# A change to a kernel

A Trainium2 kernel in Tile for eight cores. Each change is traced through the code before it is run; then its result is given, and at the end why.

## The inputs

From the reference program:

~~~python
D_MODEL = 1024
BATCH = 1
SEQ = 2048
DEPTH = 1
CHUNK = 64
NORM_EPS = 1e-6
ATT_HEADS = 8
ATT_HEAD_DIM = 64
ATT_WIDTH = ATT_HEADS * ATT_HEAD_DIM
LEFT_CHUNKS = 8
BAND_CHUNKS = LEFT_CHUNKS + 1
MAX_REL_DIST = 256
N_REL = 2 * MAX_REL_DIST + 1
MLSTM_HEADS = 4
MLSTM_HEAD_DIM = 128
MLSTM_WIDTH = MLSTM_HEADS * MLSTM_HEAD_DIM
CONV_WIDTH = 4
D_FF = 4 * D_MODEL
IN_SIZES = (ATT_WIDTH, ATT_WIDTH, ATT_WIDTH,
            MLSTM_WIDTH, MLSTM_WIDTH, MLSTM_WIDTH, MLSTM_WIDTH,
            MLSTM_HEADS, MLSTM_HEADS,
            D_MODEL, D_MODEL)
D_IN = 3 * ATT_WIDTH + 4 * MLSTM_WIDTH + 2 * MLSTM_HEADS + 2 * D_MODEL
kernel_name = "hybrid_gated_chunkattn_mlstm_block"
_drawn_inputs = setup_float32
def setup_float32(seed: int = 0) -> dict:
    key = jax.random.key(0)
    ks = jax.random.split(key, 16)
    f32 = jnp.float32
    nrm = lambda k, shape, scale: jax.random.normal(k, shape, f32) * scale
    return {
        "x": nrm(ks[0], (BATCH, SEQ, D_MODEL), 1.0),
        "mix_norm_g": 1.0 + nrm(ks[1], (DEPTH, D_MODEL), 0.02),
        "w_in": nrm(ks[2], (DEPTH, D_MODEL, D_IN), D_MODEL ** -0.5),
        "conv_w": nrm(ks[3], (DEPTH, CONV_WIDTH, 2 * MLSTM_WIDTH), CONV_WIDTH ** -0.5),
        "conv_b": nrm(ks[4], (DEPTH, 2 * MLSTM_WIDTH), 0.01),
        "b_igate": nrm(ks[5], (DEPTH, MLSTM_HEADS), 0.1),
        "b_fgate": 3.0 + 3.0 * jax.random.uniform(ks[6], (DEPTH, MLSTM_HEADS), f32),
        "rel_bias": nrm(ks[7], (DEPTH, ATT_HEADS, N_REL), 0.2),
        "mh_norm_g": 1.0 + nrm(ks[8], (DEPTH, MLSTM_WIDTH), 0.02),
        "w_att_proj": nrm(ks[9], (DEPTH, ATT_WIDTH, D_MODEL), ATT_WIDTH ** -0.5),
        "w_mlstm_proj": nrm(ks[10], (DEPTH, MLSTM_WIDTH, D_MODEL), MLSTM_WIDTH ** -0.5),
        "w_out": nrm(ks[11], (DEPTH, D_MODEL, D_MODEL), D_MODEL ** -0.5),
        "ffn_norm_g": 1.0 + nrm(ks[12], (DEPTH, D_MODEL), 0.02),
        "w_up": nrm(ks[13], (DEPTH, D_MODEL, D_FF), D_MODEL ** -0.5),
        "w_down": nrm(ks[14], (DEPTH, D_FF, D_MODEL), D_FF ** -0.5),
        "final_norm_g": 1.0 + nrm(ks[15], (D_MODEL,), 0.02),
    }
def setup_float32(seed=0):
    import zlib
    import numpy as np
    out = dict(_drawn_inputs(seed))
    spreads = {}
    factors = {'mix_norm_g': 4.739,
     'conv_b': 64.0,
     'b_igate': 200.0,
     'rel_bias': 6.763,
     'mh_norm_g': 78.421,
     'ffn_norm_g': 11.096,
     'final_norm_g': 22.894}
    for name, (base, spread) in spreads.items():
        noise = np.random.default_rng([zlib.crc32(name.encode()), seed]).standard_normal(out[name].shape)
        drawn = base * np.exp(spread * noise) if base else spread * noise
        out[name] = __import__('jax').numpy.asarray(drawn.astype(out[name].dtype))
    for name, factor in factors.items():
        out[name] = (out[name] * factor).astype(out[name].dtype)
    return out
def setup_inputs():
    return {k: jnp.asarray(v).astype(jnp.bfloat16) for k, v in setup_float32(0).items()}
~~~

## The kernel

This version passes the check below. Parts that the changes do not touch are left out, as marked.

~~~python
import math
import numpy as np
import concourse.bass as bass
from concourse import mybir
from concourse.libnrt import CoreAddress
from concourse.replica_groups import get_dma_mask_from_physical, logical_to_physical_core_id
F32 = mybir.dt.float32
BF16 = mybir.dt.bfloat16
ACT = mybir.ActivationFunctionType
ALU = mybir.AluOpType
AX = mybir.AxisListType
ENG = mybir.EngineType
GROUPS = [list(range(8))]
# ... lines 14 to 20 stand in the diff
    dst = logical_to_physical_core_id(l - l % 8 + rank, arm.node_id_4)
    a = CoreAddress.from_physical(dst)
    mask = get_dma_mask_from_physical(src, dst)
    return dict(pid=a.pnc, routing_id=a.rid, dma_engine_mask=mask), bin(mask).count("1")
def arrivals(arm, rank):
    l = arm.logical
    dst = logical_to_physical_core_id(l, arm.node_id_4)
    src = logical_to_physical_core_id(l - l % 8 + rank, arm.node_id_4)
    return bin(get_dma_mask_from_physical(src, dst)).count("1")
def kernel(tc, ins, outs):
    nc = tc.nc
    pools = []
    def open_pool(cm):
        p = cm.__enter__()
        pools.append(cm)
        return p
    def close_pool():
        pools.pop().__exit__(None, None, None)
# ... lines 39 to 46 stand in the diff
    dram = open_pool(tc.tile_pool(name="dram", bufs=1, space=bass.MemoryType.DRAM))
    mid = open_pool(tc.sbuf_pool(name="mid", bufs=1))
    work = open_pool(tc.sbuf_pool(name="work", bufs=2))
    rt = np.zeros((8, 24), np.float32)
    for r in range(8):
        rt[r, 0:8] = [0.0 if q < r else NEG for q in range(8)]
        rt[r, 8:16] = [1.0 if q < r else 0.0 for q in range(8)]
        rt[r, 16] = 0.0 if r == 0 else 1.0
        rt[r, 17] = NEG if r < 2 else 0.0
        rt[r, 18] = NEG if r < 1 else 0.0
    rtab = nc.inline_tensor(rt, name="rank_mask")
    ct = np.zeros((P, 4, P), np.float32)
    ct[:, 0, :] = np.eye(P)
    ct[:, 1, :] = np.eye(P)[::-1]
# ... lines 61 to 124 stand in the diff
    nc.vector.tensor_copy(out=idb[:], in_=idf)
    lnsc = math.log(1.0 / math.sqrt(128.0))
# ... lines 127 to 133 stand in the diff
    xn = mid.tile([P, 2, 1024], BF16, name="xn", tag="Q")
    xnT = act.tile([P, 8, 260], BF16, name="xnT")
    parT = const.tile([P, 60], F32, name="parT")
    jks = mid.tile([P, 2, 1032], BF16, name="jks", tag="N")
# ... lines 138 to 148 stand in the diff
            nc.tensor.transpose(tp[:, k, :], xn[:, i, k * P:(k + 1) * P], idb[:])
        o = slice(3 + i * P, 3 + (i + 1) * P)
# ... lines 151 to 167 stand in the diff
                             start=(k == 0), stop=(k == 7))
        return ps
    def tokM(wt, i, ps):
        for k in range(8):
# ... lines 172 to 184 stand in the diff
    nc.gpsimd.tensor_copy(out=gbc[:], in_=gbr[:])
    parh = const.tile([P, 40], F32, name="parh")
    nc.gpsimd.tensor_scalar(out=parh[:], in0=parT[:, 8:48], scalar1=0.5, scalar2=None, op0=ALU.mult)
# ... lines 188 to 209 stand in the diff
    av(0)
    for f in range(4):
        ps = featT(wk, f, 256, 3, mm())
        nc.vector.tensor_copy(out=kvs[:, f * 256:(f + 1) * 256], in_=ps[:, 0:256])
    av(1)
    band(0)
    band(1)
    for arm in tc.SwitchCoreId([ENG.Pool]):
        r = arm.logical % 8
        for d in (1, 2):
            rt_, _ = route(arm, (r + d) % 8)
            cc_kv.remote_dma(halo[:, 2 - d, :], kvs[:], remote_sem=cc_kv.sems[d - 1], **rt_)
        for d in (1, 2):
            cc_kv.wait_inc(cc_kv.sems[d - 1], arrivals(arm, (r - d) % 8), acquire=[halo[:, 2 - d, :]])
    kv_cm.__exit__(None, None, None)
    stall = mid.tile([P, 8, 532], BF16, name="stall")
    st_cm = tc.collective(replica_groups=GROUPS, shared_outs=[stall[:]], sems=1, stream="st")
    cc_st = st_cm.__enter__()
# ... lines 228 to 235 stand in the diff
    fr = mid.tile([4, 256], F32, name="fr")
# ... lines 237 to 259 stand in the diff
    conv = []
    def u_conv(wt, f, F):
        ps = featT(wt, f, 259, 0, mm())
        nc.scalar.copy(out=raw[:, F, 0:259], in_=ps[:, 0:259])
        cv = work.tile([P, 256], F32, name="cv", tag="cv", bufs=4)
        def center():
            nc.scalar.activation(out=cv[:], in_=ps[:, 3:259], func=ACT.Identity, scale=cwh[:, 3, F:F + 1], bias=cbh[:, F:F + 1])
        t0 = work.tile([P, 2, 256], F32, name="t0", tag="t0", bufs=3)
        for j in range(2):
            nc.gpsimd.tensor_tensor(out=t0[:, j, :], in0=raw[:, F, j:j + 256], in1=cwh[:, j, F:F + 1].to_broadcast([P, 256]), op=ALU.mult)
        nc.gpsimd.tensor_tensor(out=t0[:, 0, :], in0=t0[:, 0, :], in1=t0[:, 1, :], op=ALU.add)
        def taps():
            nc.vector.scalar_tensor_tensor(out=cv[:], in0=raw[:, F, 2:258], scalar=cwh[:, 2, F:F + 1], in1=cv[:],
                                           op0=ALU.mult, op1=ALU.add)
# ... lines 274 to 281 left out
    def half_tok(wt, i, c):
        ps = mm()
        for k in range(8):
            nc.tensor.matmul(ps[:, 0:256], lhsT=xnT[:, k, 3 + i * P:3 + (i + 1) * P], rhs=wt[:, k, c * 256:(c + 1) * 256],
                             start=(k == 0), stop=(k == 7))
        return ps
    def u_mv(i, c):
        ps = half_tok(wmv, i, c)
        nc.scalar.copy(out=v1[:, i, 2 * c:2 * c + 2, 0:128], in_=ps[:, 0:256].rearrange("p (h d) -> p h d", h=2))
    def u_mo(i, c):
        ps = half_tok(wmo, i, c)
        sl = so[:, i, c * 256:(c + 1) * 256]
        nc.scalar.activation(out=sl, in_=ps[:, 0:256], func=ACT.Tanh, scale=0.5)
        later.append(lambda: nc.vector.tensor_scalar(out=sl, in0=sl, scalar1=1.0, scalar2=None, op0=ALU.add))
    gw = {}
    def u_gate(b, f):
        if f % 4 == 0:
# ... lines 299 to 319 stand in the diff
        t = st_[p]
        s_t, mx = t["s"][hh], t["mx"]
        nc.vector.tensor_tensor_reduce(out=s_t[:, 0:640], in0=s_t[:, 0:640], in1=bq[i][:, 2 * f + hh, :], scale=1.0, scalar=-3.0e38,
                                       op0=ALU.add, op1=ALU.max, accum_out=mx[:, 0, hh:hh + 1])
        nc.vector.tensor_scalar(out=mx[:, 1, hh:hh + 1], in0=mx[:, 0, hh:hh + 1], scalar1=-1.0, scalar2=None, op0=ALU.mult)
    def a_exp(p, hh):
        t = st_[p]
        s_t, mx = t["s"][hh], t["mx"]
        pe = work.tile([P, 640], BF16, name="pe", tag="pe", bufs=4)
        nc.scalar.activation(out=pe[:], in_=s_t[:, 0:640], func=ACT.Exp, bias=mx[:, 1, hh:hh + 1], accum_out=mx[:, 2, hh:hh + 1])
        t["pe"][hh] = pe
    def a_tr(p, hh):
        t = st_[p]
        pt = ps1.tile([P, 5, P], BF16, name="pt", tag="pt", bufs=1)
        for n in range(5):
            nc.tensor.transpose(pt[:, n, :], t["pe"][hh][:, n * P:(n + 1) * P], idb[:])
        t["pt"] = pt
# ... lines 337 to 343 stand in the diff
        t["pT"][hh] = pT
    def a_pv(p):
        i, f = divmod(p, 4)
        t = st_.pop(p)
        mx = t["mx"]
        o_t = mm("o")
        for hh in range(2):
            h = 2 * f + hh
            for n in range(5):
                g = n + i
                b, half = (halo[:, g // 2, :], g % 2) if g < 4 else (kvs[:, :], g - 4)
                vv = b[:, 1024 + half * 512 + h * 64:1024 + half * 512 + (h + 1) * 64]
                nc.tensor.matmul(o_t[:, hh * 64:(hh + 1) * 64], lhsT=t["pT"][hh][:, n, :], rhs=vv, start=(n == 0), stop=(n == 4))
        nc.vector.reciprocal(out=mx[:, 3, :], in_=mx[:, 2, :])
        nc.vector.tensor_tensor(out=on[i][:, f * P:(f + 1) * P].rearrange("p (a d) -> p a d", a=2),
                                in0=o_t[:, 0:P].rearrange("p (a d) -> p a d", a=2),
                                in1=mx[:, 3, :].unsqueeze(2).to_broadcast([P, 2, 64]), op=ALU.mult)
    def att_out(i):
        at = mm("at")
        for f in range(4):
            nc.tensor.matmul(at[:, f * P:(f + 1) * P], lhsT=on[i][:, f * P:(f + 1) * P], rhs=jb[:], start=True, stop=True)
        nc.scalar.copy(out=attT[:, :, i * P:(i + 1) * P], in_=at[:].rearrange("p (f t) -> p f t", f=4))
    def conv_turn():
        todo = conv[:]
        conv.clear()
        for taps, silu in todo:
            taps()
        for taps, silu in todo:
            silu()
# ... lines 373 to 379 stand in the diff
        a_tr(p, 0)
        if n < 8:
# ... lines 382 to 407 stand in the diff
    nbm = mid.tile([P, 4, 2, P], F32, name="nbm")
    col = const.tile([P, 2, 3, 4], F32, name="col")
    acol = const.tile([P, 2, 4], F32, name="acol")
    wcol = const.tile([P, 2, 4], F32, name="wcol")
    def gate_scan():
        nc.vector.scalar_tensor_tensor(out=fr[:], in0=fr[:], scalar=0.0, in1=ab[:], op0=ALU.min, op1=ALU.subtract)
        nc.vector.tensor_tensor_scan(out=R[:, 2, :], data0=onesr[:], data1=fr[:], initial=0.0, op0=ALU.mult, op1=ALU.add)
        nc.vector.tensor_sub(out=R[:, 0, :], in0=gs[0:4, :], in1=R[:, 2, :])
        nc.vector.tensor_tensor_scan(out=R[:, 1, :], data0=onesr[:], data1=R[:, 0, :], initial=-3.0e38, op0=ALU.mult, op1=ALU.max)
        nc.vector.tensor_scalar(out=R[:, 3, :], in0=R[:, 1, :], scalar1=-1.0, scalar2=None, op0=ALU.mult)
        gd = dram.tile([4, 512], F32, name="gd")
        nc.sync.dma_start(out=gd[:], in_=R[:, 2:4, :].rearrange("p a b -> p (a b)"))
        gda = gd[:]
        nc.sync.dma_start(out=nbB[:], in_=bass.AP(tensor=gda.tensor, offset=gda.offset + 256, ap=[[0, P], [512, 4], [1, 256]]))
        nc.sync.dma_start(out=ends[:].rearrange("p h a -> p (h a)"), in_=bass.AP(tensor=gda.tensor, offset=gda.offset + 255, ap=[[0, P], [256, 8]]))
    jb = const.tile([P, P], BF16, name="jb")
# ... lines 424 to 444 left out
    def state_k():
        for i in range(2):
            nc.vector.tensor_tensor(out=wv1[:, i, :, :], in0=v1[:, i, :, :],
                                    in1=wcol[:, i, :].unsqueeze(2).to_broadcast([P, 4, 129]), op=ALU.mult)
            tpk = mm("tpk", BF16)
            for h in range(4):
                nc.tensor.transpose(tpk[:, h * P:(h + 1) * P], qc[:, 4 + h, i * P:(i + 1) * P], idb[:])
            nc.scalar.copy(out=kM[:, i, :], in_=tpk[:, 0:512])
    def state_send():
        for hp in range(2):
            ps = mm()
            for hh in range(2):
                h = hp * 2 + hh
                for i in range(2):
                    nc.tensor.matmul(ps[:, hh * 129:(hh + 1) * 129], lhsT=kM[:, i, h * P:(h + 1) * P], rhs=wv1[:, i, h, :],
                                     start=(i == 0), stop=(i == 1))
            nc.vector.tensor_copy(out=stt_[:, hp * 258:(hp + 1) * 258], in_=ps[:, 0:258])
        inc = cc_st.remote_dma_broadcast_einops(stall[:], stt_[:], remote_sem=cc_st.sems[0], repeat="R p f -> S p R f")
        cc_st.wait_inc(cc_st.sems[0], inc, acquire=[stall[:]])
        st_cm.__exit__(None, None, None)
# ... lines 465 to 469 left out
    def combine():
# ... lines 471 to 495 left out
    def combine_high():
        nc.scalar.activation(out=wr[:, 0:7, :], in_=wr[:, 0:7, :], func=ACT.Exp)
        nc.scalar.activation(out=tsc[:], in_=tsc[:], func=ACT.Exp, scale=-1.0)
        g = nc.gpsimd
        for r in range(7):
            src = stall[:, r, 258:516].rearrange("p (h c) -> p h c", h=2)
            wb = wr[:, r, 2:4].unsqueeze(2).to_broadcast([P, 2, 129])
            g.tensor_tensor(out=cab[:, 1 if r else 0, 2:4, :], in0=src, in1=wb, op=ALU.mult)
            if r:
                g.tensor_tensor(out=cin[:, 2:4, :] if r == 6 else cab[:, 0, 2:4, :], in0=cab[:, 0, 2:4, :], in1=cab[:, 1, 2:4, :], op=ALU.add)
    def combine_low():
        for h in range(2):
            c = cab[:, 0, h, :]
            nc.vector.tensor_scalar(out=c, in0=stall[:, 0, h * 129:(h + 1) * 129], scalar1=wr[:, 0, h:h + 1], scalar2=None, op0=ALU.mult)
            for r in range(1, 7):
                nc.vector.scalar_tensor_tensor(out=cin[:, h, :] if r == 6 else c, in0=stall[:, r, h * 129:(h + 1) * 129],
                                               scalar=wr[:, r, h:h + 1], in1=c, op0=ALU.mult, op1=ALU.add)
    def mlstm_intra(h):
        dd = work.tile([P, 3, P], BF16, name="dd", tag="dd")
        nc.scalar.activation(out=dd[:, 0, :], in_=nbm[:, h, 0, :], func=ACT.Exp, bias=acol[:, 0, h:h + 1])
        nc.scalar.activation(out=dd[:, 1, :], in_=nbB[:, h, P:2 * P], func=ACT.Exp, bias=acol[:, 0, h:h + 1])
        nc.scalar.activation(out=dd[:, 2, :], in_=nbm[:, h, 1, :], func=ACT.Exp, bias=acol[:, 1, h:h + 1])
# ... lines 518 to 524 stand in the diff
            nc.tensor.matmul(nm_[:, 0:129], lhsT=pm[:, 0, :], rhs=v1[:, 0, h, :], start=True, stop=True)
            nc.tensor.matmul(nm_[:, 129:258], lhsT=pm[:, 1, :], rhs=v1[:, 0, h, :], start=True, stop=False)
            nc.tensor.matmul(nm_[:, 129:258], lhsT=pm[:, 2, :], rhs=v1[:, 1, h, :], start=False, stop=True)
# ... lines 528 to 534 stand in the diff
    def mlstm_inter(i):
        for hp in range(2):
            ps = mm("qc_")
            for hh in range(2):
                h = hp * 2 + hh
                nc.tensor.matmul(ps[:, hh * 129:(hh + 1) * 129], lhsT=qc[:, h, i * P:(i + 1) * P], rhs=cin[:, h, :], start=True, stop=True)
            for hh in range(2):
                h = hp * 2 + hh
                nc.vector.scalar_tensor_tensor(out=hs[:, i, h, :], in0=ps[:, hh * 129:(hh + 1) * 129], scalar=tsc[:, 0, i, h:h + 1],
                                               in1=numl[:, i, h, :], op0=ALU.mult, op1=ALU.add)
                jk = work.tile([P, P], BF16, name="jk2", tag="jk2")
                nc.scalar.activation(out=jk[:], in_=hs[:, i, h, 0:128], func=ACT.Square, accum_out=dn[:, 0, i, h:h + 1])
    def mlstm_norm(i):
        hso = work.tile([P, 512], F32, name="hso", tag="hso", bufs=1)
# ... lines 549 to 555 left out
        nc.vector.tensor_scalar(out=d0, in0=d0, scalar1=1.0 / 128, scalar2=1e-6, op0=ALU.mult, op1=ALU.add)
        rsqrt(dn[:, 2, i, :], d0, 4)
# ... lines 558 to 561 left out
            nc.vector.tensor_scalar(out=ml[:, i, h * P:(h + 1) * P], in0=hso[:, h * P:(h + 1) * P], scalar1=dn[:, 3, i, h:h + 1],
                                    scalar2=None, op0=ALU.mult)
    def mlstm_tr(i):
        tpm = mm("tpm", BF16)
        for h in range(4):
# ... lines 567 to 636 stand in the diff
    close_pool()
    close_pool()
    late = open_pool(tc.sbuf_pool(name="late", bufs=1))
    wlate = open_pool(tc.sbuf_pool(name="wlate", bufs=7))
    work = open_pool(tc.sbuf_pool(name="work3", bufs=2))
    ps3 = open_pool(tc.psum_pool(name="ps3", bufs=1))
    wsrc[0] = wlate
    def m3(nm="m3", dt=F32):
        return ps3.tile([P, 512 if dt == F32 else 1024], dt, name=nm, tag="m3", bufs=5)
# ... lines 646 to 656 stand in the diff
    x2T = late.tile([P, 8, 256], BF16, name="x2T")
    s2 = const.tile([P, 2], F32, name="s2")
    def wout(i, c):
        ps = m3()
        for k in range(8):
            nc.tensor.matmul(ps[:], lhsT=yT[:, k, i * P:(i + 1) * P], rhs=wo[k // 4][:, k % 4, c * 512:(c + 1) * 512],
                             start=(k == 0), stop=(k == 7))
        sl = slice(c * 512, (c + 1) * 512)
        nc.vector.scalar_tensor_tensor(out=x2b[:, i, sl], in0=ps[:], scalar=0.5, in1=xt[:, i, sl], op0=ALU.mult, op1=ALU.add)
        nc.vector.scalar_tensor_tensor(out=x2[:, i, sl], in0=ps[:], scalar=0.5, in1=xt[:, i, sl], op0=ALU.mult, op1=ALU.add)
    def x2_transpose(i, c):
        tp = m3("tp", BF16)[:, 0:512].rearrange("p (k t) -> p k t", k=4)
        for k in range(4):
            nc.tensor.transpose(tp[:, k, :], x2b[:, i, c * 512 + k * P:c * 512 + (k + 1) * P], idb[:])
        nc.vector.tensor_tensor(out=x2T[:, c * 4:(c + 1) * 4, i * P:(i + 1) * P], in0=tp,
                                in1=fgT[:, c * 4:(c + 1) * 4].unsqueeze(2).to_broadcast([P, 4, P]), op=ALU.mult)
# ... lines 673 to 680 left out
    def up(wt, j, f, t0, t1):
        ps = m3()
# ... lines 683 to 711 left out
        wsrc[0] = wlate if j < 5 else wpool
# ... lines 713 to 726 left out
    def send(j, src, n, stores):
        dst = late.tile([P, 8, n], BF16, name=f"oall{j}")
        with tc.collective(replica_groups=GROUPS, shared_outs=[dst[:]], sems=1, stream=f"o{j}") as cc:
            for arm in tc.SwitchCoreId([ENG.Pool]):
                r = arm.logical % 8
                if r:
                    rt_, _ = route(arm, 0)
                    cc.remote_dma(dst[:, r, :], src, remote_sem=cc.sems[0], **rt_)
# ... lines 735 to 794 left out
~~~

## The check

Each version is built for the chip and then run in the instruction-level simulator with its race detector on. The run must end, and the outputs must be finite and agree with the reference within bounds. A version can fail by a data race, a semaphore race, a deadlock, NaN or inf, wrong values, a read of memory that it has not written, or a refusal by the build. The simulator fills memory that was never written with NaN and refuses most reads of bytes that still belong to an earlier tile. Tile gives a tile its slot at its first write; tiles of one tag take their slots in the order in which the code first writes them, while other ready work may be reordered; a deadlock over slots is found when the kernel is built. The race detector takes semaphore waits and drains, with what follows from them, as order. Queue order serves between TensorE's matmuls and transposes, except in the row-tile case below; on another engine it does not order a compute instruction's write after an earlier compute instruction's read, whatever the distance. It also counts as data races, when nothing orders them, two engines on one PSUM bank and 32-partition quadrant, reads included; two matmuls from different row tiles of one tiling mode into one bank and quadrant; and two Pool instructions in which different Q7 cores both read or both write the same 16 partitions, the cores being counted from each operand's start partition. A wait on an engine's compute instruction covers its earlier compute instructions. Most reads of SBUF or PSUM bytes last written under another tensor's name are refused, padding included.

## Change 1, to the kernel above

~~~diff
--- before.py
+++ after.py
@@ -14,7 +14,7 @@
 NEG = -1.0e30
 P = 128
 def input_shard_spec():
-    return {}
+    return {"x": (None, ("core_a", "core_b", "hbm"), None)}
 def route(arm, rank):
     l = arm.logical
     src = logical_to_physical_core_id(l, arm.node_id_4)
@@ -39,8 +39,6 @@
     x_d = ins["x"]
     wi = ins["w_in"][0, :, :]
     out_d = outs[0]
-    pid = nc.partition_id()
-    spid = nc.sync.partition_id()
     const = open_pool(tc.sbuf_pool(name="const", bufs=1))
     act = open_pool(tc.sbuf_pool(name="act", bufs=1))
     wpool = open_pool(tc.sbuf_pool(name="wpool", bufs=4))
@@ -61,64 +59,88 @@
     ct[:, 2, :] = np.where(np.arange(P)[None, :] >= np.arange(P)[:, None], 0.0, NEG)
     ct[:, 3, :] = (np.arange(P)[None, :] % 64 == np.arange(P)[:, None] % 64) / 1024.0
     ctt = nc.inline_tensor(ct.reshape(P, 4 * P), name="consts")
+    idt = nc.inline_tensor(np.eye(P).astype(np.float32), name="ident")
     regA = tc.manual_schedule()
     regA.__enter__()
-    kvs = mid.tile([P, 2048], BF16, name="kvs")
-    halo = mid.tile([P, 2, 2048], BF16, name="halo")
+    kvs = mid.tile([P, 2072], BF16, name="kvs")
+    halo = mid.tile([P, 2, 2072], BF16, name="halo")
     kv_cm = tc.collective(replica_groups=GROUPS, shared_outs=[halo[:]], sems=2, stream="kv")
     cc_kv = kv_cm.__enter__()
     warm = const.tile([P, 1], F32, name="warm")
     nc.vector.memset(warm[:], 0.0)
-    nc.scalar.activation(out=warm[:], in_=warm[:], func=ACT.Exp)
     xt = act.tile([P, 2, 1024], BF16, name="xt")
-    for i in range(2):
-        nc.sync.dma_start(out=xt[:, i, :], in_=x_d[0, bass.ds(pid * 256 + i * P, P), :])
+    nc.sync.dma_start(out=xt[:, 0, :], in_=x_d[0, 0:P, :])
+    nc.scalar.dma_start(out=xt[:, 1, :], in_=x_d[0, P:2 * P, :])
     ctab = const.tile([P, 4, P], F32, name="ctab")
-    nc.scalar.dma_start(out=ctab[:].rearrange("p a b -> p (a b)"), in_=ctt[:, :])
+    rb = const.tile([8, 513], BF16, name="rb")
+    nc.scalar.dma_start(out=rb[:], in_=ins["rel_bias"][0, :, :])
+    nc.scalar.dma_start(out=ctab[:, 0, :], in_=idt[:, :])
     par = const.tile([48, P], BF16, name="par")
     par2 = const.tile([12, P], BF16, name="par2")
     nc.scalar.dma_start(out=par[0:8, :], in_=ins["mix_norm_g"][0, :].rearrange("(k p) -> k p", p=P))
     nc.scalar.dma_start(out=par[8:40, :], in_=ins["conv_w"][0, :, :].flatten().rearrange("(k p) -> k p", p=P))
     nc.scalar.dma_start(out=par[40:48, :], in_=ins["conv_b"][0, :].rearrange("(k p) -> k p", p=P))
+    nc.scalar.activation(out=warm[:], in_=warm[:], func=ACT.Exp)
     offs = dict(aq=0, ak=512, av=1024, mq=1536, mk=2048, mv=2560, mo=3072, gate=3584, ga=3592, gm=4616)
     wsrc = [wpool]
-    def load_cols(src, c0, nm, after=None):
+    def load_cols(src, c0, nm, after=None, parts=1):
         t = wsrc[0].tile([P, 8, 512], BF16, name=nm, tag="w")
-        d = nc.sync.dma_start(out=t[:], in_=src[:, c0:c0 + 512].rearrange("(k p) c -> p k c", p=P))
-        if after is not None:
-            tc.add_manual_dep(d.ins, after.ins.name, mybir.DependencyInfo(mybir.DependencyClass.Sync, mybir.DependencyReason.DATA),
-                              reason="behind the send of k and v")
+        n = 8 // parts
+        for q in range(parts):
+            d = nc.sync.dma_start(out=t[:, q * n:(q + 1) * n, :], in_=src[q * n * P:(q + 1) * n * P, c0:c0 + 512].rearrange("(k p) c -> p k c", p=P))
+            if after is not None:
+                behind(d, after)
         return t
+    def behind(d, after):
+        tc.add_manual_dep(d.ins, after.ins.name, mybir.DependencyInfo(mybir.DependencyClass.Sync, mybir.DependencyReason.DATA),
+                          reason="behind the send of k and v")
     def load_rows(src, r0, nm):
         t = wsrc[0].tile([P, 4, 1024], BF16, name=nm, tag="w")
         nc.sync.dma_start(out=t[:], in_=src[r0:r0 + 512, :].rearrange("(k p) c -> p k c", p=P))
         return t
-    wv = load_cols(wi, offs["av"], "wv")
-    wk = load_cols(wi, offs["ak"], "wk")
-    xhs = mid.tile([P, 2, 1024], BF16, name="xhs", tag="H")
-    xh = xhs[0:3, 0, :]
-    prev = ((pid + 7) % 8) * 256 + 253
-    nc.sync.dma_start(out=xh, in_=x_d[0, bass.ds(prev, 3), :])
-    rm = const.tile([P, 24], F32, name="rm")
-    nc.sync.dma_start(out=par2[0:4, :], in_=ins["mh_norm_g"][0, :].rearrange("(k p) -> k p", p=P))
-    nc.sync.dma_start(out=par2[4:12, :], in_=ins["ffn_norm_g"][0, :].rearrange("(k p) -> k p", p=P))
-    nc.sync.dma_start(out=rm[:], in_=rtab[bass.ds(pid, 1), :].to_broadcast([P, 24]))
+    wv = load_cols(wi, offs["av"], "wv", parts=2)
     mhalf = const.tile([P, 8], F32, name="mhalf")
     nc.gpsimd.memset(mhalf[:], -0.5)
+    rv = const.tile([8, 768], BF16, name="rv")
+    nc.gpsimd.tensor_copy(out=rv[:, 0:384], in_=rb[:, 512:513].to_broadcast([8, 384]))
+    nc.gpsimd.tensor_copy(out=rv[:, 383:767], in_=rb[:, 129:513][:, ::-1])
+    nc.gpsimd.tensor_copy(out=rv[:, 767:768], in_=rb[:, 129:130])
     gbr = const.tile([36, 1], BF16, name="gbr")
     nc.gpsimd.memset(gbr[:], 0.0)
     wgp = const.tile([P, 8, 36], BF16, name="wgp")
     nc.gpsimd.memset(wgp[:], 0.0)
     onesr = const.tile([4, 256], F32, name="onesr")
     nc.gpsimd.memset(onesr[:], 1.0)
-    rb = const.tile([8, 513], BF16, name="rb")
-    nc.gpsimd.dma_start(out=rb[:], in_=ins["rel_bias"][0, :, :])
-    rv = const.tile([8, 768], BF16, name="rv")
-    nc.gpsimd.tensor_copy(out=rv[:, 0:384], in_=rb[:, 512:513].to_broadcast([8, 384]))
-    nc.gpsimd.tensor_copy(out=rv[:, 383:767], in_=rb[:, 129:513][:, ::-1])
-    nc.gpsimd.tensor_copy(out=rv[:, 767:768], in_=rb[:, 129:130])
+    v1 = mid.tile([P, 2, 4, 129], BF16, name="v1")
+    nc.gpsimd.memset(v1[:, :, :, 128:129], 1.0)
+    bq = [mid.tile([P, 8, 640], BF16, name=f"bq{i}") for i in range(2)]
+    for i in range(2):
+        nc.gpsimd.memset(bq[i][64:128, :, 576:640], NEG)
+        nc.gpsimd.memset(bq[i][0:64, :, 0:64], NEG)
+    rvd = dram.tile([8, 768], BF16, name="rvd")
+    nc.sync.dma_start(out=rvd[:], in_=rv[:])
     wg = const.tile([P, 8, 8], BF16, name="wg")
-    nc.gpsimd.dma_start(out=wg[:], in_=wi[:, 3584:3592].rearrange("(k p) c -> p k c", p=P))
+    wk = load_cols(wi, offs["ak"], "wk")
+    base = rvd[:]
+    cb8 = const.tile([P, 8], BF16, name="cb8")
+    nc.sync.dma_start(out=bq[1][:, :, 256:576], in_=bass.AP(tensor=base.tensor, offset=base.offset + 256, ap=[[1, P], [768, 8], [1, 320]]))
+    nc.sync.dma_start(out=bq[1][0:64, :, 576:640], in_=bass.AP(tensor=base.tensor, offset=base.offset + 576, ap=[[1, 64], [768, 8], [1, 64]]))
+    nc.sync.dma_start(out=cb8[:], in_=bass.AP(tensor=base.tensor, offset=base.offset, ap=[[0, P], [768, 8]]))
+    rm = const.tile([P, 24], F32, name="rm")
+    spid = nc.sync.partition_id()
+    nc.sync.dma_start(out=rm[:], in_=rtab[bass.ds(spid, 1), :].to_broadcast([P, 24]))
+    nc.sync.dma_start(out=wg[:], in_=wi[:, 3584:3592].rearrange("(k p) c -> p k c", p=P))
+    nc.sync.dma_start(out=gbr[0:4, :], in_=ins["b_igate"][0, :].unsqueeze(1))
+    nc.sync.dma_start(out=gbr[32:36, :], in_=ins["b_fgate"][0, :].unsqueeze(1))
+    wq = load_cols(wi, offs["aq"], "wq")
+    wmk = wsrc[0].tile([P, 8, 512], BF16, name="wmk", tag="w")
+    def load_mk(c):
+        return nc.sync.dma_start(out=wmk[:, :, c * 256:(c + 1) * 256],
+                                 in_=wi[:, offs["mk"] + c * 256:offs["mk"] + (c + 1) * 256].rearrange("(k p) c -> p k c", p=P))
+    load_mk(0)
+    nc.sync.dma_start(out=par2[0:4, :], in_=ins["mh_norm_g"][0, :].rearrange("(k p) -> k p", p=P))
+    nc.sync.dma_start(out=par2[4:12, :], in_=ins["ffn_norm_g"][0, :].rearrange("(k p) -> k p", p=P))
+    nc.sync.dma_start(out=ctab[:, 1:4, :].rearrange("p a b -> p (a b)"), in_=ctt[:, P:4 * P])
     idf = ctab[:, 0, :]
     cmask = ctab[:, 2, :]
     idb = const.tile([P, P], BF16, name="idb")
@@ -127,7 +149,14 @@
     def rsqrt(out, in_, n, np_=P):
         nc.gpsimd.tensor_tensor(out=out, in0=in_, in1=mhalf[0:np_, 0:n], op=ALU.pow)
     ps1 = open_pool(tc.psum_pool(name="ps1", bufs=1))
+    S = ps1.tile([P, 2048], F32, name="S")
+    turn = [0, False]
     def mm(nm="mm", dt=F32):
+        turn[0] += 1
+        if turn[1] and turn[0] % 2:
+            b = turn[0] // 2 % 4
+            t = S[:, b * 512:(b + 1) * 512]
+            return t if dt == F32 else t.bitcast(dt)
         return ps1.tile([P, 512 if dt == F32 else 1024], dt, name=nm, tag="mm", bufs=3)
     ss = const.tile([P, 2], F32, name="ss")
     rstd = const.tile([P, 2], F32, name="rstd")
@@ -138,11 +167,6 @@
     gT = parT[:, 0:8]
     mgT = parT[:, 48:52]
     fgT = parT[:, 52:60]
-    def norm_scale(i):
-        nc.vector.tensor_scalar(out=ss[:, i:i + 1], in0=ss[:, i:i + 1], scalar1=1.0 / 1024, scalar2=1e-6,
-                                op0=ALU.mult, op1=ALU.add)
-        rsqrt(rstd[:, i:i + 1], ss[:, i:i + 1], 1)
-        nc.vector.tensor_scalar(out=xn[:, i, :], in0=xt[:, i, :], scalar1=rstd[:, i:i + 1], scalar2=None, op0=ALU.mult)
     def norm_transpose(i):
         tp = mm("tp", BF16)[:].rearrange("p (k c) -> p k c", k=8)
         for k in range(8):
@@ -151,17 +175,18 @@
         nc.vector.tensor_tensor(out=xnT[:, 0:5, o], in0=tp[:, 0:5, :], in1=gT[:, 0:5].unsqueeze(2).to_broadcast([P, 5, P]), op=ALU.mult)
         for k in range(5, 8):
             nc.scalar.activation(out=xnT[:, k, o], in_=tp[:, k, :], func=ACT.Copy, scale=gT[:, k:k + 1])
-    for i in range(2):
-        nc.scalar.activation(out=jks[:, i, 0:1024], in_=xt[:, i, :], func=ACT.Square, accum_out=ss[:, i:i + 1])
+    nc.scalar.activation(out=jks[:, 0, 0:1024], in_=xt[:, 0, :], func=ACT.Square, accum_out=ss[:, 0:1])
+    nc.vector.tensor_tensor_reduce(out=jks[:, 1, 0:1024], in0=xt[:, 1, :], in1=xt[:, 1, :], scale=1.0, scalar=0.0,
+                                   op0=ALU.mult, op1=ALU.add, accum_out=ss[:, 1:2])
     pp = mm("pp", BF16)
     nc.tensor.transpose(pp[:, 0:48], par[:], idb[0:48, 0:48])
+    nc.vector.tensor_scalar(out=ss[:], in0=ss[:], scalar1=1.0 / 1024, scalar2=1e-6, op0=ALU.mult, op1=ALU.add)
+    rsqrt(rstd[:], ss[:], 2)
     nc.vector.tensor_copy(out=parT[:, 0:48], in_=pp[:, 0:48])
-    norm_scale(0)
-    norm_scale(1)
+    for i in range(2):
+        nc.vector.tensor_scalar(out=xn[:, i, :], in0=xt[:, i, :], scalar1=rstd[:, i:i + 1], scalar2=None, op0=ALU.mult)
     norm_transpose(0)
     norm_transpose(1)
-    nc.gpsimd.dma_start(out=gbr[0:4, :], in_=ins["b_igate"][0, :].unsqueeze(1))
-    nc.gpsimd.dma_start(out=gbr[32:36, :], in_=ins["b_fgate"][0, :].unsqueeze(1))
     def featT(wt, f, n, c0, ps):
         for k in range(8):
             nc.tensor.matmul(ps[:, 0:n], lhsT=wt[:, k, f * P:(f + 1) * P], rhs=xnT[:, k, c0:c0 + n],
@@ -172,13 +197,7 @@
             nc.tensor.matmul(ps[:, 0:512], lhsT=xnT[:, k, 3 + i * P:3 + (i + 1) * P], rhs=wt[:, k, :],
                              start=(k == 0), stop=(k == 7))
         return ps
-    sh = const.tile([3, 2], F32, name="sh")
-    xnh = xhs[0:3, 1, :]
-    nc.scalar.activation(out=jks[0:3, 0, 0:1024], in_=xh, func=ACT.Square, accum_out=sh[:, 0:1])
-    nc.vector.tensor_scalar(out=sh[:, 0:1], in0=sh[:, 0:1], scalar1=1.0 / 1024, scalar2=1e-6, op0=ALU.mult, op1=ALU.add)
-    rsqrt(sh[:, 1:2], sh[:, 0:1], 1, 3)
-    nc.vector.tensor_mul(out=sh[:, 1:2], in0=sh[:, 1:2], in1=rm[0:3, 16:17])
-    nc.vector.tensor_scalar(out=xnh, in0=xh, scalar1=sh[:, 1:2], scalar2=None, op0=ALU.mult)
+    nc.gpsimd.tensor_copy(out=kvs[:, 2048:2072].rearrange("p (k c) -> p k c", c=3), in_=xnT[:, :, 256:259])
     nc.gpsimd.tensor_copy(out=wgp[:, :, 0:4], in_=wg[:, :, 0:4])
     nc.gpsimd.tensor_copy(out=wgp[:, :, 32:36], in_=wg[:, :, 4:8])
     gbc = const.tile([36, 1], F32, name="gbc")
@@ -188,22 +207,20 @@
     cwh = parh[:, 0:32].rearrange("p (j k) -> p j k", j=4)
     cbh = parh[:, 32:40]
     mgh = const.tile([P, 4], F32, name="mgh")
-    wq = load_cols(wi, offs["aq"], "wq")
-    rvd = dram.tile([8, 768], BF16, name="rvd")
-    nc.sync.dma_start(out=rvd[:], in_=rv[:])
-    base = rvd[:]
-    toep = bass.AP(tensor=base.tensor, offset=base.offset + 256, ap=[[1, P], [768, 8], [1, 384]])
-    bq = [mid.tile([P, 8, 640], BF16, name=f"bq{i}") for i in range(2)]
-    cb8 = const.tile([P, 8], BF16, name="cb8")
-    nc.sync.dma_start(out=bq[1][:, :, 256:640], in_=toep)
-    nc.sync.dma_start(out=cb8[:], in_=bass.AP(tensor=base.tensor, offset=base.offset, ap=[[0, P], [768, 8]]))
     def band(i):
-        segs = ((0, 256, 17), (256, 512, 18), (512, 640, 19)) if i == 0 else ((0, 128, 17), (128, 256, 18), (256, 384, 18))
-        for (c0, c1, m) in segs:
-            src = cb8[:].unsqueeze(2).to_broadcast([P, 8, c1 - c0]) if c1 <= 256 else bq[1][:, :, c0:c1]
-            nc.vector.tensor_scalar(out=bq[i][:, :, c0:c1], in0=src, scalar1=rm[:, m:m + 1], scalar2=None, op0=ALU.add)
-        nc.vector.memset(bq[i][64:128, :, 576:640], NEG)
-        nc.vector.memset(bq[i][0:64, :, 0:64], NEG)
+        def seg(p0, p1, c0, c1, m):
+            src = cb8[p0:p1, :].unsqueeze(2).to_broadcast([p1 - p0, 8, c1 - c0]) if c1 <= 256 else bq[1][p0:p1, :, c0:c1]
+            nc.vector.tensor_scalar(out=bq[i][p0:p1, :, c0:c1], in0=src, scalar1=rm[p0:p1, m:m + 1], scalar2=None, op0=ALU.add)
+        seg(64, P, 0, 64, 17)
+        if i == 0:
+            seg(0, P, 64, 256, 17)
+            seg(0, P, 256, 512, 18)
+            nc.vector.tensor_copy(out=bq[0][:, :, 512:576], in_=bq[1][:, :, 512:576])
+            nc.vector.tensor_copy(out=bq[0][0:64, :, 576:640], in_=bq[1][0:64, :, 576:640])
+        else:
+            seg(0, P, 64, 128, 17)
+            seg(0, P, 128, 256, 18)
+            seg(0, P, 256, 384, 18)
     def av(i):
         ps = tokM(wv, i, mm())
         nc.scalar.copy(out=kvs[:, 1024 + i * 512:1024 + (i + 1) * 512], in_=ps[:])
@@ -228,8 +245,8 @@
     gps = mm("gps")
     for k in range(8):
         gmm = nc.tensor.matmul(gps[0:36, 0:256], lhsT=wgp[:, k, :], rhs=xnT[:, k, 3:259], start=(k == 0), stop=(k == 7))
-    wmk = load_cols(wi, offs["mk"], "wmk", after=gmm)
-    wmv = load_cols(wi, offs["mv"], "wmv")
+    behind(load_mk(1), gmm)
+    wmv = load_cols(wi, offs["mv"], "wmv", after=gmm)
     wmq = load_cols(wi, offs["mq"], "wmq")
     gs = mid.tile([36, 256], F32, name="gs")
     nc.vector.tensor_scalar(out=gs[:], in0=gps[0:36, 0:256], scalar1=gbc[:], scalar2=None, op0=ALU.add)
@@ -237,23 +254,21 @@
     nc.vector.tensor_copy(out=fr[:], in_=gs[32:36, :])
     ab = mid.tile([4, 256], F32, name="ab")
     nc.vector.scalar_tensor_tensor(out=ab[:], in0=fr[:], scalar=-1.0, in1=fr[:], op0=ALU.mult, op1=ALU.max)
+    nc.scalar.activation(out=ab[:], in_=ab[:], func=ACT.Exp, scale=-1.0)
+    nc.scalar.activation(out=ab[:], in_=ab[:], func=ACT.Ln, bias=1.0)
+    nc.scalar.activation(out=warm[:], in_=warm[:], func=ACT.Exp, scale=0.0)
     qT = mid.tile([P, 4, 256], BF16, name="qT")
     for f in range(4):
         ps = featT(wq, f, 256, 3, mm())
-        nc.scalar.activation(out=qT[:, f, :].rearrange("p (i t) -> p i t", i=2)[:, :, ::-1],
-                             in_=ps[:, 0:256].rearrange("p (i t) -> p i t", i=2), func=ACT.Copy, scale=0.125)
-        if f == 1:
-            nc.scalar.activation(out=ab[:], in_=ab[:], func=ACT.Exp, scale=-1.0)
-            nc.scalar.activation(out=ab[:], in_=ab[:], func=ACT.Ln, bias=1.0)
-    tph = mm("tph", BF16)[:, 0:32].rearrange("p (k c) -> p k c", k=8)
-    for k in range(8):
-        nc.tensor.transpose(tph[:, k, 0:3], xnh[:, k * P:(k + 1) * P], idb[0:3, 0:3])
-    nc.vector.tensor_tensor(out=xnT[:, :, 0:3], in0=tph[:, :, 0:3],
-                            in1=gT.unsqueeze(2).to_broadcast([P, 8, 3]), op=ALU.mult)
+        qo = qT[:, f, :].rearrange("p (i t) -> p i t", i=2)[:, :, ::-1]
+        qi = ps[:, 0:256].rearrange("p (i t) -> p i t", i=2)
+        if f < 2:
+            nc.vector.tensor_scalar(out=qo, in0=qi, scalar1=0.125, scalar2=None, op0=ALU.mult)
+        else:
+            nc.scalar.activation(out=qo, in_=qi, func=ACT.Copy, scale=0.125)
+    nc.scalar.activation(out=xnT[:, :, 0:3], in_=halo[:, 1, 2048:2072].rearrange("p (k c) -> p k c", c=3), func=ACT.Copy, scale=rm[:, 16:17])
     raw = mid.tile([P, 8, 260], BF16, name="raw", tag="B")
     qc = mid.tile([P, 8, 256], BF16, name="qc", tag="Q")
-    v1 = mid.tile([P, 2, 4, 129], BF16, name="v1")
-    nc.gpsimd.memset(v1[:, :, :, 128:129], 1.0)
     so = mid.tile([P, 2, 512], BF16, name="so")
     tg = [act.tile([P, 8, 256], BF16, name=f"tg{b}") for b in range(2)]
     later = []
@@ -299,21 +314,25 @@
             gw[b] = load_cols(wi, (offs["ga"], offs["gm"])[b] + (f // 4) * 512, f"wg{b}{f // 4}")
         ps = featT(gw[b], f % 4, 256, 3, mm())
         nc.scalar.activation(out=tg[b][:, f, :], in_=ps[:, 0:256], func=ACT.Tanh, scale=0.5)
-    attT = act.tile([P, 4, 256], BF16, name="attT")
+    attT = mid.tile([P, 4, 256], BF16, name="attT")
     on = [mid.tile([P, 512], BF16, name=f"on{i}") for i in range(2)]
     st_ = {}
     def a_scores(p):
         i, f = divmod(p, 4)
-        s_t = [ps1.tile([P, 1024], F32, name=f"s{hh}", tag="s", bufs=2) for hh in range(2)]
+        slot = [(2 * p + hh) % 3 for hh in range(2)]
+        s_t = [S[:, 640 * t:640 * (t + 1)] for t in slot]
         if i == 0:
-            runs = [(512, 640, kvs[:, :], 0), (0, 256, halo[:, 0, :], 0), (256, 512, halo[:, 1, :], 0)]
+            src = [(halo[:, 0, :], 0, 0, 2), (halo[:, 1, :], 0, 2, 4), (kvs[:, :], 0, 4, 5)]
         else:
-            runs = [(384, 512, kvs[:, :], 0), (512, 640, kvs[:, :], 128), (0, 128, halo[:, 0, :], 128), (128, 384, halo[:, 1, :], 0)]
-        for (c0, c1, src, o) in runs:
-            for hh in range(2):
-                p0 = hh * 64
-                nc.tensor.matmul(s_t[hh][:, c0:c1], lhsT=qT[p0:p0 + 64, f, i * P:(i + 1) * P],
-                                 rhs=src[p0:p0 + 64, f * 256 + o:f * 256 + o + (c1 - c0)], start=True, stop=True)
+            src = [(halo[:, 0, :], 128, 0, 1), (halo[:, 1, :], 0, 1, 3), (kvs[:, :], 0, 3, 5)]
+        for (t, o, b0, b1) in src:
+            cuts = sorted({b0, b1} | {4 - q for q in slot if b0 < 4 - q < b1})
+            for c0, c1 in zip(cuts[:-1], cuts[1:]):
+                for hh in range(2):
+                    p0 = hh * 64
+                    a = f * 256 + o + (c0 - b0) * P
+                    nc.tensor.matmul(s_t[hh][:, c0 * P:c1 * P], lhsT=qT[p0:p0 + 64, f, i * P:(i + 1) * P],
+                                     rhs=t[p0:p0 + 64, a:a + (c1 - c0) * P], start=True, stop=True)
         st_[p] = dict(s=s_t, mx=work.tile([P, 4, 2], F32, name="mx", tag="mx", bufs=3), pe=[None, None], pT=[None, None])
     def a_max(p, hh):
         i, f = divmod(p, 4)
@@ -337,7 +356,7 @@
     def a_cp(p, hh):
         t = st_[p]
         pT = work.tile([P, 5, P], BF16, name="pT", tag="pT", bufs=3)
-        if hh == 0:
+        if hh == 0 or p >= 5:
             nc.vector.tensor_copy(out=pT[:], in_=t["pt"][:])
         else:
             nc.scalar.copy(out=pT[:], in_=t["pt"][:])
@@ -373,7 +392,7 @@
         for fn in later:
             fn()
         later.clear()
-    def att_step(p, u1=None, u2=None):
+    def att_step(p, u1, u2, u3):
         n = p + 1
         if n < 8:
             a_scores(n)
@@ -382,26 +401,26 @@
             a_max(n, 0)
             a_exp(n, 0)
         a_cp(p, 0)
-        c1 = u1() if u1 else None
+        before = conv[:]
+        conv.clear()
+        c1 = u1()
+        if c1:
+            c1()
         if n < 8:
             a_max(n, 1)
-        old = conv[:-1] if c1 else conv[:]
-        new = conv[-1:] if c1 else []
+        u2()
         a_tr(p, 1)
         a_cp(p, 1)
         if n < 8:
             a_exp(n, 1)
-        if c1:
-            c1()
-        conv[:] = old
+        began = conv[:]
+        conv[:] = before
         conv_turn()
-        conv[:] = new
-        c2 = u2() if u2 else None
-        if c2:
-            c2()
+        conv[:] = began
+        u3()
         a_pv(p)
     R = mid.tile([P, 1032], F32, name="R", tag="R")[0:4, 0:1024].rearrange("p (a b) -> p a b", a=4)
-    nbB = mid.tile([P, 4, 256], F32, name="nbB", tag="H")
+    nbB = mid.tile([P, 4, 256], F32, name="nbB")
     ends = const.tile([P, 4, 2], F32, name="ends")
     stt_ = mid.tile([P, 532], BF16, name="stt_")
     sts = stt_[:, 516:532].bitcast(F32)
@@ -518,7 +537,7 @@
         sT = mm("sT")
         nc.tensor.matmul(sT[:, 0:256], lhsT=qc[:, 4 + h, 0:128], rhs=qc[:, h, :], start=True, stop=True)
         nc.tensor.matmul(sT[:, 256:384], lhsT=qc[:, 4 + h, 128:256], rhs=qc[:, h, 128:256], start=True, stop=True)
-        pm = work.tile([P, 3, P], BF16, name="pm", tag="pm")
+        pm = work.tile([P, 3, P], BF16, name="pm", tag="pm", bufs=4)
         nc.vector.tensor_tensor(out=pm[:], in0=sT[:, 0:384].rearrange("p (a b) -> p a b", a=3), in1=dd[:], op=ALU.mult)
         def out():
             nm_ = mm("nm")
@@ -528,7 +547,7 @@
             for i in range(2):
                 nc.scalar.activation(out=numl[:, i, h, :], in_=nm_[:, i * 129:(i + 1) * 129], func=ACT.Copy, scale=tsc[:, 1, i, h:h + 1])
         return out
-    mlT = mid.tile([P, 4, 256], BF16, name="mlT")
+    mlT = act.tile([P, 4, 256], BF16, name="mlT")
     dn = const.tile([P, 4, 2, 4], F32, name="dn")
     hs = mid.tile([P, 2, 4, 129], F32, name="hs", tag="B")
     ml = mid.tile([P, 2, 512], BF16, name="ml", tag="kM")
@@ -567,70 +586,61 @@
             nc.tensor.transpose(tpm[:, h * P:(h + 1) * P], ml[:, i, h * P:(h + 1) * P], idb[:])
         nc.vector.tensor_tensor(out=mlT[:, :, i * P:(i + 1) * P], in0=tpm[:, 0:512].rearrange("p (h t) -> p h t", h=4),
                                 in1=mgh[:].unsqueeze(2).to_broadcast([P, 4, P]), op=ALU.mult)
-    gu = [lambda b=b, f=f: u_gate(b, f) for b in (1, 0) for f in range(8)]
+    gu = [lambda b=b, f=f: u_gate(b, f) for b in (0, 1) for f in range(8)]
     gi = iter(gu)
     def g(n=1):
         for _ in range(n):
             next(gi)()
+    def u_none():
+        pass
+    gate_scan()
+    u_conv(wmk, 0, 4)()
+    u_conv(wmk, 1, 5)()
     a_scores(0)
     for hh in range(2):
         a_max(0, hh)
         a_exp(0, hh)
-    gate_scan()
-    c = u_conv(wmk, 0, 4)
-    c()
-    att_step(0, lambda: u_conv(wmk, 1, 5), lambda: u_conv(wmk, 2, 6))
     wmo = load_cols(wi, offs["mo"], "wmo")
-    att_step(1, lambda: u_conv(wmk, 3, 7), lambda: u_mv(0, 0))
+    att_step(0, lambda: u_conv(wmk, 2, 6), lambda: u_mv(0, 0), lambda: u_mv(0, 1))
     gate_cols()
-    att_step(2, lambda: u_mv(0, 1), lambda: u_mv(1, 0))
+    att_step(1, lambda: u_conv(wmk, 3, 7), lambda: u_mv(1, 0), lambda: u_mv(1, 1))
     gate_w()
-    att_step(3, lambda: u_conv(wmq, 0, 0), lambda: u_mv(1, 1))
+    att_step(2, lambda: u_conv(wmq, 0, 0), lambda: u_mo(0, 0), lambda: u_mo(0, 1))
+    state_k()
+    att_step(3, lambda: u_conv(wmq, 1, 1), lambda: u_mo(1, 0), lambda: u_mo(1, 1))
+    state_send()
+    att_step(4, lambda: u_conv(wmq, 2, 2), g, g)
     att_out(0)
-    att_step(4, lambda: u_conv(wmq, 1, 1), state_k)
-    state_send()
-    att_step(5, lambda: u_conv(wmq, 2, 2), lambda: u_mo(0, 0))
-    att_step(6, lambda: u_conv(wmq, 3, 3), lambda: u_mo(0, 1))
-    att_step(7, lambda: u_mo(1, 0), lambda: u_mo(1, 1))
-    conv_turn()
-    g(2)
-    combine()
-    combine_high()
-    o0 = mlstm_intra(0)
+    att_step(5, lambda: u_conv(wmq, 3, 3), g, g)
+    outs_ = []
+    att_step(6, g, g, lambda: (g(), combine(), combine_high()))
+    outs_.append(mlstm_intra(0))
+    att_step(7, g, lambda: (g(), combine_low(), outs_.append(mlstm_intra(1))), g)
+    turn[1] = True
+    outs_.append(mlstm_intra(2))
+    outs_.append(mlstm_intra(3))
+    g()
+    for o in outs_:
+        o()
     att_out(1)
     g()
-    o1 = mlstm_intra(1)
-    combine_low()
-    g()
-    o0()
-    g()
-    o2 = mlstm_intra(2)
-    o1()
-    g()
-    o3 = mlstm_intra(3)
-    o2()
-    g()
-    o3()
-    g()
     mlstm_inter(0)
+    mlstm_inter(1)
     g()
     mlstm_norm(0)
-    mlstm_inter(1)
-    g(2)
     mlstm_norm(1)
-    g(2)
-    mlstm_tr(0)
     g(3)
-    mlstm_tr(1)
+    wa = load_rows(ins["w_att_proj"][0, :, :], 0, "wa")
     wm = load_rows(ins["w_mlstm_proj"][0, :, :], 0, "wm")
-    wa = load_rows(ins["w_att_proj"][0, :, :], 0, "wa")
     y2T = act.tile([P, 8, 256], BF16, name="y2T")
     yT = act.tile([P, 8, 256], BF16, name="yT")
     for f in range(8):
-        pm_ = mm("pm_")
+        if f in (4, 6):
+            mlstm_tr(f // 2 - 2)
+        pa = mm("pa")
         for k in range(4):
-            nc.tensor.matmul(pm_[:, 0:256], lhsT=wm[:, k, f * P:(f + 1) * P], rhs=mlT[:, k, :], start=(k == 0), stop=(k == 3))
-        nc.vector.scalar_tensor_tensor(out=y2T[:, f, :], in0=tg[1][:, f, :], scalar=1.0, in1=pm_[:, 0:256], op0=ALU.add, op1=ALU.mult)
+            nc.tensor.matmul(pa[:, 0:256], lhsT=wa[:, k, f * P:(f + 1) * P], rhs=attT[:, k, :], start=(k == 0), stop=(k == 3))
+        nc.vector.scalar_tensor_tensor(out=y2T[:, f, :], in0=tg[0][:, f, :], scalar=1.0, in1=pa[:, 0:256], op0=ALU.add, op1=ALU.mult)
     wo = [load_rows(ins["w_out"][0, :, :], 512 * r, f"wo{r}") for r in range(2)]
     regA.__exit__(None, None, None)
     close_pool()
@@ -646,11 +656,11 @@
     regC = tc.manual_schedule(engines={ENG.PE})
     regC.__enter__()
     for f in range(8):
-        pa = m3("pa")
+        pm_ = m3("pm_")
         for k in range(4):
-            nc.tensor.matmul(pa[:, 0:256], lhsT=wa[:, k, f * P:(f + 1) * P], rhs=attT[:, k, :], start=(k == 0), stop=(k == 3))
+            nc.tensor.matmul(pm_[:, 0:256], lhsT=wm[:, k, f * P:(f + 1) * P], rhs=mlT[:, k, :], start=(k == 0), stop=(k == 3))
         y1 = work.tile([P, 256], BF16, name="y1", tag="y1", bufs=3)
-        nc.vector.scalar_tensor_tensor(out=y1[:], in0=tg[0][:, f, :], scalar=1.0, in1=pa[:, 0:256], op0=ALU.add, op1=ALU.mult)
+        nc.vector.scalar_tensor_tensor(out=y1[:], in0=tg[1][:, f, :], scalar=1.0, in1=pm_[:, 0:256], op0=ALU.add, op1=ALU.mult)
         nc.vector.tensor_add(out=yT[:, f, :], in0=y1[:], in1=y2T[:, f, :])
     x2 = late.tile([P, 2, 1024], F32, name="x2")
     x2b = late.tile([P, 2, 1024], BF16, name="x2b", tag="xb")
~~~

### Trace

1. Hunks in order.
- `input_shard_spec` now shards x. `pid` goes and `spid` moves down.
- kvs/halo widen to 2072. x is read as `x_d[0, 0:P, :]`. The identity comes from `idt`, the rest of ctab later. The first Exp moves behind DMAs on the scalar queue.
- `load_cols` gains `parts`; `load_mk` loads wmk in halves. The tables, bq memsets, rvd, bq/cb8, rm, wg and gbr loads are reordered.
- PSUM: `S = ps1.tile([P, 2048], F32)` replaces the "s" tiles; `mm` may return 512-column slices of S once `turn[1]` is set.
- Norm: one square on VectorE, one rsqrt for both. The separate halo norm is removed, and kvs columns 2048:2072 carry it.
- `band` is split by partitions. wmk/wmv dependencies change. qT is shared by two engines.
- `a_scores` uses three 640-column slots of S; `a_cp` and `att_step` change.
- nbB loses its tag, pm has 4 bufs, attT and mlT swap pools, the main sequence is reordered, and wa/wm swap places.

2. Does sharded x leave the right rows? `x_d[0, 0:P, :]` and `x_d[0, P:2 * P, :]` cover 256 rows, which is 2048/8. The three preceding tokens formerly came from `x_d[0, bass.ds(prev, 3), :]`. Now the sender copies `xnT[:, :, 256:259]`, which are its tokens 253 to 255 because tokens start at column 3. `halo[:, 2 - d, :]` with d=1 is index 1, the previous rank, and the reader uses `halo[:, 1, 2048:2072]`. The sender has already applied gT. Rank 0 receives finite data from rank 7 and multiplies by `rm[:, 16:17]` = 0. Widths agree: 8*3 = 24. The values are right.

3. Who writes bq before it is read? Partitions 64:128, columns 576:640 come from the Pool memset; 0:64 of those columns from the DMA at offset 576, whose step-1 partition walk equals the old 256+320. Columns 256:576 come from the 320-wide DMA. bq[0] takes 64:256 and, on partitions 64:128, also 0:64 from cb8, 256:512 from bq[1] with rm, 512:576 by copy (rm column 19 was 0), and the other corners by copy and memset. `band(0)` reads bq[1] 256:384 before `band(1)` alters it in place. All 640 columns are written in both bands. The rv copies overlap at column 383, but both write one tile, and Tile adds the wait between them.

4. Tag "w", four slots: wv, wk, wq, wmk fill them. Then wmv takes wk's, wmq wv's, wmo wq's, gw takes wmk's from step 4, and later gates, wa, wm, wo follow as slots come free. wv is last read by `av(1)`, and wmk by u_conv in att_step(1), before gw[0]'s load is needed in att_step(4). Each slot's last reader precedes the reader of the new tile, so no cycle shows.

5. Gate count: att_step 4 gives 2, 5 gives 2, 6 gives 3, 7 gives 3, making 10. Then g(), g(), g(), g(3) make 16, equal to the list. tg[0] is filled by the first eight, before `pa` is multiplied by tg[0]. tg[1] is complete before regC. attT in mid is read by `pa` before the pools close; mlT in act outlives them.

6. Conv order: tiles 4 and 5 precede att_step(0), which turns them. Tile 6 begins in 0 and turns in 1, 7 begins in 1 and turns in 2, so state_k after 2 has qc 4..7. Tiles 0 to 3 begin in 2 to 5 and turn by att_step(6), before mlstm_intra(0).

7. PSUM size: S is 2048*4 = 8192 bytes, four banks; mm takes three, pt (1280 bytes) one. The total is eight.

8. Does any score matmul cross a bank? Slot 0 is columns 0:640 with its boundary at 512, block 4 = 4-0. Slot 1 is 640:1280 with 1024 at block 3 = 4-1. Slot 2 is 1280:1920 with 1536 at block 2 = 4-2. The `cuts` set contains those numbers, so no matmul spans two banks.

9. Do the two heads share a bank? The operands are `qT[p0:p0 + 64, ...]` with p0 = 0 for hh=0 and 64 for hh=1, K=64. These are two row tiles of one tiling mode. The output has all 128 partitions, hence all four quadrants. Run p=0: slot = [0, 1], i=0, f=0.
- halo[0], blocks 0:2: hh0 writes S 0:256, bank 0; hh1 writes 640:896, bank 1.
- halo[1], cut at 3. Blocks 2:3: hh0 256:384, bank 0; hh1 896:1024, bank 1.
- Blocks 3:4: hh0 384:512, bank 0; hh1 1024:1152, bank 2.
- kvs, blocks 4:5: hh0 512:640, bank 1; hh1 1152:1280, bank 2.

So hh1 (row tile 64) writes bank 1 at 640:896 and 896:1024, then hh0 (row tile 0) writes bank 1 at 512:640.

10. Does anything order that pair? All eight are consecutive TensorE instructions in `a_scores(0)`, with no reader, wait or drain between. The readers are `a_max(0, 0)` and `a_max(0, 1)`, issued afterwards. Queue order is all that stands between these two TensorE writes, and queue order does not serve across row tiles of one tiling mode in one bank and quadrant. The Trainium skill's page on PSUM states that different row tiles may not access one bank at the same time, that software must synchronise them, and that such writes into one bank and quadrant raise the collision error. The columns being disjoint does not help, since the conflict is by bank and quadrant.

11. Was it so before? `ps1.tile([P, 1024], F32, ... tag="s", bufs=2)` gave each head its own two banks, so hh0 and hh1 never met. The packed slots remove that. The conflict recurs: p=2 has slots [1, 2]; hh1 writes 1280:1536 in bank 2, and hh0 blocks 3:4 write 1024:1152 in bank 2. p=1 has slots [2, 0], banks 2,3 and 0,1, which do not meet. p=3 repeats p=0.

12. Remaining: VectorE or ScalarE reads of S beside TensorE writes are two engines within one tensor, and Tile serialises same-bank pairs there. When `turn[1]` is set, mm slices of S are whole banks of the same tensor, tracked likewise. Their matmuls use either the full rows or come after the score readers, so they add nothing new. `pm` bufs=4 holds the four tiles kept until `outs_` runs. Left-out lines are not judged.

13. Weighing: inputs, bands, halo tail, slots of weights and gate counts close. The packing of scores into 640-column slots puts two row tiles into one bank and quadrant with only queue order between them, on every schedule, already in the first `a_scores(0)`. Nothing at build time was found to refuse it. The forecast is a data race on PSUM bank 1 between the hh=1 matmuls at columns 640:1024 and the hh=0 matmul at 512:640.

Verdict before the run: it fails with a data race (chance of passing: 9 in 100).

### Result

The version failed with a data race.

~~~text
concourse.bass_interp.WorkerRaceCondition: Worker process crashed during simulation: 2 (exit code 1), 3 (exit code 1), 4 (exit code 1), 5 (exit code 1), 6 (exit code 1)
Worker 2 raised bass_rust.PsumBankConflict: PSUM bank conflict (core 1): PE WRITE(S_184) and the earlier PE WRITE(S_184) both use PSUM bank 1, partitions 0-31, and nothing orders them: the earlier instruction is PE instruction #250 and engine PE is only synchronized with PE instructions through #210. PSUM collision: two Tensor Engine matmuls from different row tiles (stationary operands at SBUF partitions 64 and 0, tiling mode 64x128) write the same PSUM bank quadrant (partitions 0-127 and 0-127) without ordering. The PE array runs different row tiles of one tiling mode concurrently; on trn2 t [cut]
Prior Instruction I-2493 :  PE Matmult out=[dt.float32@S_184_set+896:[[2048, 128], [1, 128]]] in=[dt.bfloat16@halo_114_set+267288:[[4144, 64], [1, 128]], dt.bfloat16@qT_2379_set+65536:[[1024, 64], [1, 128]]] start_tensor_calc=True stop_tensor_calc=True tile_size=(64, 128) tile_position=(64, 0) ldweights=False  layer=timed_kernel
Current Instruction I-2496 :  PE Matmult out=[dt.float32@S_184_set+512:[[2048, 128], [1, 128]]] in=[dt.bfloat16@kvs_113_set:[[2072, 64], [1, 128]], dt.bfloat16@qT_2379_set:[[1024, 64], [1, 128]]] start_tensor_calc=True stop_tensor_calc=True tile_size=(64, 128) tile_position=(0, 0) ldweights=False  layer=timed_kernel
Prior Instruction Traceback:
File "kernel.py", line 599, in kernel
a_scores(0)
File "kernel.py", line 334, in a_scores
nc.tensor.matmul(s_t[hh][:, c0 * P:c1 * P], lhsT=qT[p0:p0 + 64, f, i * P:(i + 1) * P],
~~~

## Trying a fix

Steps 9 and 10 found this fault: prior matmul #250 writes S+896 from row tile 64, the current one S+512 from row tile 0, both in bank 1, unordered. A repair must remove the differing row tiles; zero-padded queries do so and keep the packed slots. No other printed bank pair shows it.

~~~diff
--- before.py
+++ after.py
@@ -258,13 +258,17 @@
     nc.scalar.activation(out=ab[:], in_=ab[:], func=ACT.Ln, bias=1.0)
     nc.scalar.activation(out=warm[:], in_=warm[:], func=ACT.Exp, scale=0.0)
-    qT = mid.tile([P, 4, 256], BF16, name="qT")
+    qT = mid.tile([P, 2, 4, 256], BF16, name="qT")
+    nc.vector.memset(qT[64:128, 0, :, :], 0.0)
+    nc.vector.memset(qT[0:64, 1, :, :], 0.0)
     for f in range(4):
         ps = featT(wq, f, 256, 3, mm())
-        qo = qT[:, f, :].rearrange("p (i t) -> p i t", i=2)[:, :, ::-1]
-        qi = ps[:, 0:256].rearrange("p (i t) -> p i t", i=2)
-        if f < 2:
-            nc.vector.tensor_scalar(out=qo, in0=qi, scalar1=0.125, scalar2=None, op0=ALU.mult)
-        else:
-            nc.scalar.activation(out=qo, in_=qi, func=ACT.Copy, scale=0.125)
+        for hh in range(2):
+            p0 = hh * 64
+            qo = qT[p0:p0 + 64, hh, f, :].rearrange("p (i t) -> p i t", i=2)[:, :, ::-1]
+            qi = ps[p0:p0 + 64, 0:256].rearrange("p (i t) -> p i t", i=2)
+            if f < 2:
+                nc.vector.tensor_scalar(out=qo, in0=qi, scalar1=0.125, scalar2=None, op0=ALU.mult)
+            else:
+                nc.scalar.activation(out=qo, in_=qi, func=ACT.Copy, scale=0.125)
     nc.scalar.activation(out=xnT[:, :, 0:3], in_=halo[:, 1, 2048:2072].rearrange("p (k c) -> p k c", c=3), func=ACT.Copy, scale=rm[:, 16:17])
     raw = mid.tile([P, 8, 260], BF16, name="raw", tag="B")
@@ -330,8 +334,7 @@
             for c0, c1 in zip(cuts[:-1], cuts[1:]):
                 for hh in range(2):
-                    p0 = hh * 64
                     a = f * 256 + o + (c0 - b0) * P
-                    nc.tensor.matmul(s_t[hh][:, c0 * P:c1 * P], lhsT=qT[p0:p0 + 64, f, i * P:(i + 1) * P],
-                                     rhs=t[p0:p0 + 64, a:a + (c1 - c0) * P], start=True, stop=True)
+                    nc.tensor.matmul(s_t[hh][:, c0 * P:c1 * P], lhsT=qT[:, hh, f, i * P:(i + 1) * P],
+                                     rhs=t[:, a:a + (c1 - c0) * P], start=True, stop=True)
         st_[p] = dict(s=s_t, mx=work.tile([P, 4, 2], F32, name="mx", tag="mx", bufs=3), pe=[None, None], pT=[None, None])
     def a_max(p, hh):
~~~

Every score matmul now spans all 128 rows, so no two row tiles exist and queue order serves within a bank. The other head's rows meet zeros in `qT` and finite keys, so sums stay the same. The new cost is 2048 bytes per partition in `mid`; the left-out tiles make that total uncertain, though room is likely. A fault later than the first `a_scores(0)` may have been hidden by the early stop. Chance of passing: 76 in 100.

The patched version passed the check.

The run confirms that the fault is gone; the patched version was not run on a chip. The patch cures it and keeps the 640-column slots. It gives up the overlap of two row tiles, and it costs 2048 bytes per partition, four more writes of `qT` and two memsets. "A repair must remove the differing row tiles" is too strict: a wait between the two heads' writes into a shared bank, or slots that give the two heads no bank in common, would also remove the race. "No other printed bank pair shows it" is false: for p=2 and p=5, slots [1, 2], the heads met in bank 2. The one patch mends these too.

## Why change 1 failed

The deciding rule is on the Trainium skill's page on PSUM: different row tiles may not access one bank at the same time, and software must synchronise them. Before the change, each head's `[P, 1024]` tile under tag "s" filled two banks of its own. A chip can be harmed too, if the two writes run at the same time: the page measured error 1004 for such writes at 4 or more fp32 columns per matmul, and these are 128 wide.

The trace in hindsight. Steps 9 and 10 decided it, and they hold. Recounted: eight matmuls in `a_scores(0)`, of which the reported two are the fourth and the seventh; slots [2, 0] for p=1 and [1, 2] for p=2; eight PSUM banks; 10 + 6 = 16 gate units.

Step 6 rests partly on left-out lines, since where `u_conv` appends to `conv` is not printed. The run showed no second fault. The doubts closed in steps 2 to 6 concern code that the patch does not touch; the patched version's pass supports them as a whole, in the simulator only, and tests none of those hunks alone.

To carry over. When matmuls of one tiling mode come from different row tiles, as those of two heads with K=64 at partitions 0 and 64 do, compute the 2 KiB bank (512 fp32 columns) and the 32-partition quadrants of every output. Where two row tiles write one bank and quadrant with only queue order between them, it is a race even at disjoint columns.
